# A change to a kernel

A Trainium2 kernel in Tile for eight cores. Each change is traced through the code before it is run; then its result is given, and at the end why.

## The reference

~~~python
import jax, jax.numpy as jnp
from jax import lax
import numpy as np
D_MODEL = 1024
BATCH = 1
SEQ = 1024
DEPTH = 1
D_MIX = D_MODEL
SB_HEADS = 8
SB_HEAD_DIM = 64
D_SB = SB_HEADS * SB_HEAD_DIM
D_RG = D_MIX - D_SB
RG_BLOCKS = 8
RG_BLOCK_DIM = D_RG // RG_BLOCKS
CONV_WIDTH = 4
RG_C = 8.0
D_IN_PROJ = 3 * D_SB + 2 * D_RG
Q_BLOCK = 128
PEER_HEADS = 8
PEER_N_KEYS = 128
PEER_N_EXPERTS = PEER_N_KEYS * PEER_N_KEYS
PEER_D_KEY = 256
PEER_HALF = PEER_D_KEY // 2
PEER_TOPK = 16
TOKEN_CHUNK = 128
EPS = 1e-6
kernel_name = "hymba_stickbreak_rglru_peer"
def rms_norm(x, g):
    xf = x.astype(jnp.float32)
    y = xf * lax.rsqrt(jnp.mean(xf * xf, axis=-1, keepdims=True) + EPS)
    return (y * g.astype(jnp.float32)).astype(x.dtype)
def stick_breaking_attention(q, k, v):
    B, H, S, Dh = q.shape
    nb = S // Q_BLOCK
    scale = Dh ** -0.5
    kpos = jnp.arange(S)
    def block(i):
        q_blk = lax.dynamic_slice_in_dim(q, i * Q_BLOCK, Q_BLOCK, axis=2)
        qpos = i * Q_BLOCK + jnp.arange(Q_BLOCK)
        causal = kpos[None, :] < qpos[:, None]
        z = jnp.einsum('bhqd,bhkd->bhqk', q_blk, k).astype(jnp.float32) * scale
        log_beta = jax.nn.log_sigmoid(z)
        log_one_minus = jnp.where(causal, jax.nn.log_sigmoid(-z), 0.0)
        suffix = lax.cumsum(log_one_minus, axis=3, reverse=True) - log_one_minus
        w = jnp.where(causal, jnp.exp(log_beta + suffix), 0.0)
        return jnp.einsum('bhqk,bhkd->bhqd', w.astype(v.dtype), v)
    out = lax.map(block, jnp.arange(nb))
    return out.transpose(1, 2, 0, 3, 4).reshape(B, H, S, Dh)
def causal_depthwise_conv(x, w, bias):
    S = x.shape[1]
    xp = jnp.pad(x, ((0, 0), (CONV_WIDTH - 1, 0), (0, 0)))
    y = xp[:, 0:S, :] * w[0]
    for j in range(1, CONV_WIDTH):
        y = y + xp[:, j:j + S, :] * w[j]
    return y + bias
def rg_lru(x, w_a, b_a, w_x, b_x, lam):
    B, S, C = x.shape
    xb = x.reshape(B, S, RG_BLOCKS, RG_BLOCK_DIM)
    r = jax.nn.sigmoid(jnp.einsum('bsni,nij->bsnj', xb, w_a).reshape(B, S, C) + b_a)
    i_gate = jax.nn.sigmoid(jnp.einsum('bsni,nij->bsnj', xb, w_x).reshape(B, S, C) + b_x)
    log_a = -RG_C * r.astype(jnp.float32) * jax.nn.softplus(-lam.astype(jnp.float32))
    a = jnp.exp(log_a)
    b = jnp.sqrt(-jnp.expm1(2.0 * log_a)) * (i_gate * x).astype(jnp.float32)
    def step(h, ab):
        a_t, b_t = ab
        h = a_t * h + b_t
        return h, h
    h0 = jnp.zeros((B, C), jnp.float32)
    _, hs = lax.scan(step, h0, (a.transpose(1, 0, 2), b.transpose(1, 0, 2)))
    return hs.transpose(1, 0, 2).astype(x.dtype)
def peer_ffn(x, w_query, sub_keys, expert_u, expert_v):
    B, S, D = x.shape
    T = B * S
    xt = x.reshape(T // TOKEN_CHUNK, TOKEN_CHUNK, D)
    def chunk(xc):
        q = jnp.einsum('td,dhk->thk', xc, w_query)
        q = q.reshape(TOKEN_CHUNK, PEER_HEADS, 2, PEER_HALF)
        s = jnp.einsum('thpk,hpnk->thpn', q, sub_keys).astype(jnp.float32)
        top_s, top_i = lax.top_k(s, PEER_TOPK)
        cand_s = top_s[:, :, 0, :, None] + top_s[:, :, 1, None, :]
        cand_i = top_i[:, :, 0, :, None] * PEER_N_KEYS + top_i[:, :, 1, None, :]
        cand_s = cand_s.reshape(TOKEN_CHUNK, PEER_HEADS, PEER_TOPK * PEER_TOPK)
        cand_i = cand_i.reshape(TOKEN_CHUNK, PEER_HEADS, PEER_TOPK * PEER_TOPK)
        best_s, best_pos = lax.top_k(cand_s, PEER_TOPK)
        idx = jnp.take_along_axis(cand_i, best_pos, axis=-1)
        g = jax.nn.softmax(best_s, axis=-1)
        u = jnp.take(expert_u, idx, axis=0)
        v = jnp.take(expert_v, idx, axis=0)
        act = jax.nn.gelu(jnp.einsum('td,thkd->thk', xc, u))
        return jnp.einsum('thk,thkd->td', (g * act).astype(v.dtype), v)
    y = lax.map(chunk, xt)
    return y.reshape(B, S, D)
def setup_float32(seed: int = 0) -> dict:
    key = jax.random.key(0)
    ks = jax.random.split(key, 24)
    f32 = jnp.float32
    def nrm(k, shape, scale):
        return jax.random.normal(k, shape, f32) * scale
    def gain(k, shape):
        return 1.0 + 0.02 * jax.random.normal(k, shape, f32)
    u_a = jax.random.uniform(ks[11], (DEPTH, D_RG), f32, 0.9, 0.999)
    a_base = u_a ** (1.0 / RG_C)
    rg_lambda = jnp.log(a_base) - jnp.log1p(-a_base)
    return {
        "x": jax.random.normal(ks[0], (BATCH, SEQ, D_MODEL), f32),
        "norm_mix": gain(ks[1], (DEPTH, D_MODEL)),
        "w_in": nrm(ks[2], (DEPTH, D_MODEL, D_IN_PROJ), D_MODEL ** -0.5),
        "q_norm": gain(ks[3], (DEPTH, SB_HEAD_DIM)),
        "k_norm": gain(ks[4], (DEPTH, SB_HEAD_DIM)),
        "conv_w": nrm(ks[5], (DEPTH, CONV_WIDTH, D_RG), CONV_WIDTH ** -0.5),
        "conv_b": nrm(ks[6], (DEPTH, D_RG), 0.01),
        "rg_w_a": nrm(ks[7], (DEPTH, RG_BLOCKS, RG_BLOCK_DIM, RG_BLOCK_DIM), RG_BLOCK_DIM ** -0.5),
        "rg_b_a": nrm(ks[8], (DEPTH, D_RG), 0.01),
        "rg_w_x": nrm(ks[9], (DEPTH, RG_BLOCKS, RG_BLOCK_DIM, RG_BLOCK_DIM), RG_BLOCK_DIM ** -0.5),
        "rg_b_x": nrm(ks[10], (DEPTH, D_RG), 0.01),
        "rg_lambda": rg_lambda,
        "out_norm_sb": gain(ks[12], (DEPTH, D_SB)),
        "out_norm_rg": gain(ks[13], (DEPTH, D_RG)),
        "w_out": nrm(ks[14], (DEPTH, D_MIX, D_MODEL), D_MIX ** -0.5),
        "norm_ffn": gain(ks[15], (DEPTH, D_MODEL)),
        "peer_w_query": nrm(ks[16], (DEPTH, D_MODEL, PEER_HEADS, PEER_D_KEY), D_MODEL ** -0.5),
        "peer_sub_keys": nrm(ks[17], (DEPTH, PEER_HEADS, 2, PEER_N_KEYS, PEER_HALF), PEER_HALF ** -0.5),
        "peer_u": nrm(ks[18], (DEPTH, PEER_N_EXPERTS, D_MODEL), D_MODEL ** -0.5),
        "peer_v": nrm(ks[19], (DEPTH, PEER_N_EXPERTS, D_MODEL), PEER_HEADS ** -0.5),
    }
def reference_float32(x, norm_mix, w_in, q_norm, k_norm, conv_w, conv_b, rg_w_a, rg_b_a,
              rg_w_x, rg_b_x, rg_lambda, out_norm_sb, out_norm_rg, w_out, norm_ffn,
              peer_w_query, peer_sub_keys, peer_u, peer_v):
    B, S, _ = x.shape
    for l in range(DEPTH):
        h = rms_norm(x, norm_mix[l])
        proj = jnp.einsum('bsd,de->bse', h, w_in[l])
        q = proj[:, :, 0:D_SB]
        k = proj[:, :, D_SB:2 * D_SB]
        v = proj[:, :, 2 * D_SB:3 * D_SB]
        x_rg = proj[:, :, 3 * D_SB:3 * D_SB + D_RG]
        g_rg = proj[:, :, 3 * D_SB + D_RG:D_IN_PROJ]
        def to_heads(t):
            return t.reshape(B, S, SB_HEADS, SB_HEAD_DIM).transpose(0, 2, 1, 3)
        qh = rms_norm(to_heads(q), q_norm[l])
        kh = rms_norm(to_heads(k), k_norm[l])
        o_sb = stick_breaking_attention(qh, kh, to_heads(v))
        o_sb = o_sb.transpose(0, 2, 1, 3).reshape(B, S, D_SB)
        x_rg = causal_depthwise_conv(x_rg, conv_w[l], conv_b[l])
        o_rg = rg_lru(x_rg, rg_w_a[l], rg_b_a[l], rg_w_x[l], rg_b_x[l], rg_lambda[l])
        o_rg = o_rg * jax.nn.gelu(g_rg)
        mixed = jnp.concatenate(
            [rms_norm(o_sb, out_norm_sb[l]), rms_norm(o_rg, out_norm_rg[l])], axis=-1)
        x = x + jnp.einsum('bse,ed->bsd', mixed, w_out[l])
        h = rms_norm(x, norm_ffn[l])
        x = x + peer_ffn(h, peer_w_query[l], peer_sub_keys[l], peer_u[l], peer_v[l])
    return x
_drawn_inputs = setup_float32
def setup_float32(seed=0):
    import zlib
    import numpy as np
    out = dict(_drawn_inputs(seed))
    spreads = {}
    factors = {'q_norm': 4.887,
     'k_norm': 5.635,
     'rg_b_a': 24.264,
     'rg_b_x': 8.0,
     'out_norm_sb': 10.563,
     'out_norm_rg': 10.247,
     'norm_ffn': 10.064}
    for name, (base, spread) in spreads.items():
        noise = np.random.default_rng([zlib.crc32(name.encode()), seed]).standard_normal(out[name].shape)
        drawn = base * np.exp(spread * noise) if base else spread * noise
        out[name] = __import__('jax').numpy.asarray(drawn.astype(out[name].dtype))
    for name, factor in factors.items():
        out[name] = (out[name] * factor).astype(out[name].dtype)
    return out
def setup_inputs():
    return {k: jnp.asarray(v).astype(jnp.bfloat16) for k, v in setup_float32(0).items()}
def reference(**inputs):
    out = reference_float32(**{k: v.astype(jnp.float32) for k, v in inputs.items()})
    return jax.tree.map(lambda v: v.astype(jnp.bfloat16), out)
~~~

## The kernel

This version passes the check below. Parts that the changes do not touch are left out, as marked.

~~~python
import concourse.bass as bass
import concourse.tile as tile
from concourse import mybir
from concourse.kernels.custom_comms import mesh
F32 = mybir.dt.float32
BF = mybir.dt.bfloat16
U32 = mybir.dt.uint32
ALU = mybir.AluOpType
ACT = mybir.ActivationFunctionType
AX = mybir.AxisListType
GROUPS = [list(range(8))]
ALL = ("core_a", "core_b", "hbm")
EPS = 1e-6
NEG = -1.0e9
def dbg(name, ap):
    pass
def input_shard_spec():
    return {
        "conv_w": (None, None, ALL),
        "conv_b": (None, ALL),
        "rg_w_a": (None, ALL, None, None),
        "rg_b_a": (None, ALL),
        "rg_w_x": (None, ALL, None, None),
        "rg_b_x": (None, ALL),
        "rg_lambda": (None, ALL),
        "peer_u": (None, ALL, None),
        "peer_v": (None, ALL, None),
    }
def kernel(tc, ins, outs):
    from contextlib import ExitStack
    with ExitStack() as es:
        _body(es, tc, ins, outs)
def _body(es, tc, ins, outs):
    nc = tc.nc
    V, S, G, T = nc.vector, nc.scalar, nc.gpsimd, nc.tensor
    out = outs[0]
    KB = 1024
    big = es.enter_context(tc.tile_pool(name="big", bufs=1))
    sm = es.enter_context(tc.tile_pool(name="sm", bufs=1))
    ps = es.enter_context(tc.tile_pool(name="ps", bufs=7, space=bass.MemoryType.PSUM))
    dr = es.enter_context(tc.tile_pool(name="dr", bufs=1, space=bass.MemoryType.DRAM))
    def bigt(shape, dt, off, name):
        return big.tile(shape, dt, offset=int(off * KB), name=name)
    def psum(shape=(128, 512), dt=F32):
        return ps.tile(list(shape), dt, name="pt", tag="pt")
    def psum1(shape):
        return ps.tile(list(shape), F32, name="po", tag="po", bufs=1)
    def powr(o, i, p):
        S.activation(out=o, in_=i, func=ACT.Ln)
        S.activation(out=o, in_=o, func=ACT.Exp, scale=p)
    pid = nc.sync.partition_id()
    pids = nc.scalar.partition_id()
    ENG = mybir.EngineType
    es.enter_context(tc.manual_schedule(engines={ENG.PE, ENG.Activation, ENG.DVE, ENG.Pool}))
    xT = bigt([128, 8, 1024], BF, 80, "xT")
    UT = [bigt([128, 8, 1024], BF, 16 * c, f"UT{c}") for c in range(2)]
# ... lines 57 to 60 left out
    def wload(q, p, g):
        q.dma_start(out=wdst[:, g], in_=wsrc[:, g, :, bass.ds(p * 64, 64)])
    def xload(k, q=nc.sync):
        q.dma_start_transpose(out=xT[:, k, :], in_=ins["x"][0][:, k * 128:(k + 1) * 128])
    wload(nc.scalar, pids, 0)
    wload(nc.scalar, pids, 1)
    cols = sm.tile([128, 16], BF, name="cols")
    xload(0)
    with nc.allow_non_contiguous_dma(reason="small vectors"):
        nc.sync.dma_start(out=cols[64:128, 0:1], in_=ins["k_norm"][0].rearrange("(p o) -> p o", o=1))
    for k in range(1, 8):
        xload(k)
    wload(nc.sync, pid, 2)
    wo = bigt([128, 8, 1024], BF, 64, "wo")
    nc.sync.dma_start(out=wo[0:64], in_=ins["w_out"][0, 0:512].rearrange("(r p) n -> p r n", p=64))
    nc.sync.dma_start(out=wo[64:128], in_=ins["w_out"][0, 512:1024].rearrange("(r p) n -> p r n", p=64))
    ksrc = ins["peer_sub_keys"][0].rearrange("h p n k -> (h p n) k")
    for c in range(2):
        nc.sync.dma_start_transpose(out=keysT[:, c * 8:(c + 1) * 8, :].rearrange("p a b -> p (a b)"), in_=ksrc[c * 1024:(c + 1) * 1024, :])
    def uload(c):
        for k in range(8):
            nc.sync.dma_start_transpose(out=UT[c][:, k, :], in_=ins["peer_u"][0][c * 1024:(c + 1) * 1024, k * 128:(k + 1) * 128])
    uload(0)
    gmix = sm.tile([128, 8], BF, name="gmix")
    gout = sm.tile([128, 8], BF, name="gout")
    wgate = sm.tile([128, 2, 64], BF, name="wgate")
    with nc.allow_non_contiguous_dma(reason="small vectors"):
        def c1(src):
            return src.rearrange("(p o) -> p o", o=1)
# ... lines 90 to 92 left out
    ident = sm.tile([128, 128], BF, name="ident")
    ones = sm.tile([128, 128], BF, name="ones")
    wrm = bigt([128, 512], BF, 141, "wrm")
    V.memset(wrm[:], 0.0)
    def warm(n):
        pt = psum()
        for _ in range(n):
            T.matmul(pt[:], wrm[:, 0:128], wrm[:], start=True, stop=True)
    def warm1(n):
        pt = psum1([128, 512])
        for _ in range(n):
            T.matmul(pt[:], wrm[:, 0:128], wrm[:], start=True, stop=True)
    tri = sm.tile([128, 128], BF, name="tri")
    cmask = sm.tile([128, 128], BF, name="cmask")
    bones = sm.tile([128, 128], BF, name="bones")
    cst = sm.tile([128, 4], F32, name="cst")
    pair = bigt([128, 128], F32, 191.5, "pair")
    one1 = sm.tile([1, 1], F32, name="one1")
# ... lines 111 to 115 left out
    bst = sm.tile([128, 2], BF, name="bst")
    mhalf = sm.tile([128, 8], F32, name="mhalf")
# ... lines 118 to 120 left out
    V.memset(bst[64:128, 1:2], 1.0 / 512)
    V.memset(cst[:, 0:1], EPS)
    V.memset(cst[:, 1:2], 1.0e-37)
    V.memset(cst[:, 2:3], 1.0)
    V.memset(cst[:, 3:4], 1.0e-19)
    V.memset(one1[:], 1.0)
    G.affine_select(out=ident[:], in_=ones[:], pattern=[[-1, 128]], compare_op=ALU.is_equal,
# ... lines 128 to 137 left out
    iota_b = sm.tile([128, 128], BF, name="iota_b")
# ... lines 139 to 153 left out
    def b3(t, n):
        return t[:].unsqueeze(2).broadcast_to([128, 8, n])
    PH = [slice(64, 128), slice(0, 64)]
    PG = [slice(0, 64), slice(64, 128)]
# ... lines 158 to 166 left out
    at = bigt([128, 512], F32, 156, "at")
    tt = bigt([128, 512], F32, 158, "tt")
    vv = bigt([128, 512], F32, 160, "vv")
    it = bigt([128, 512], BF, 162, "it")
    iy = bigt([128, 512], BF, 163, "iy")
# ... lines 172 to 179 left out
    sqb = bigt([128, 1024], BF, 186, "sqb")
    vt = bigt([128, 8, 64], BF, 188, "vt")
    exh = [bigt([128, 8, 64], BF, 189 + h, f"ex{h}") for h in range(2)]
    exf = [e[:].rearrange("p a b -> p (a b)") for e in exh]
    q2 = bigt([128, 1024], BF, 192, "q2")
    k2 = bigt([128, 1024], BF, 194, "k2")
    klo = bigt([128, 1024], BF, 196, "klo")
    G.memset(klo[64:128, :], 0.0)
    gmixf = sm.tile([128, 8], F32, name="gmixf")
    colsf = sm.tile([128, 16], F32, name="colsf")
    goutf = sm.tile([128, 8], F32, name="goutf")
    rcol = sm.tile([128, 8], F32, name="rcol")
    dg = sm.tile([128, 4, 64], BF, name="dg")
    spl = sm.tile([128, 4], F32, name="spl")
    H = [slice(0, 512), slice(512, 1024)]
    S.preload_act_table_set("natural_log_exp_and_others")
    V.tensor_copy(out=gmixf[:], in_=gmix[:])
    S.activation(out=sq[:, 0, :], in_=xT[:, 0, :], func=ACT.Square)
    for k0, k1 in ((0, 2), (2, 4), (4, 8)):
        K4 = slice(k0, k1)
        V.tensor_tensor(out=wqk32[:, K4], in0=wraw[:, K4, 0:128], in1=gmixf[:, K4].unsqueeze(2).broadcast_to([128, k1 - k0, 128]), op=ALU.mult)
        V.tensor_copy(out=wqkh[:, K4], in_=wqk32[:, K4])
        V.tensor_tensor(out=wqkl[:, K4], in0=wqk32[:, K4], in1=wqkh[:, K4], op=ALU.subtract)
    S.activation(out=sq[:, 1, :], in_=xT[:, 1, :], func=ACT.Square)
    pqk = [psum(), psum()]
    warm(14)
    pss = [psum(), psum()]
    def sqadd(o, i):
        V.tensor_tensor(out=sq[:, o, :], in0=sq[:, o, :], in1=sq[:, i, :], op=ALU.add)
    def qk(h, k):
        T.matmul(pqk[h][:], wqkh[:, k, :], xT[:, k, H[h]], start=k == 0, stop=False)
        T.matmul(pqk[h][:], wqkl[:, k, :], xT[:, k, H[h]], start=False, stop=k == 7)
    def pssmm(h):
        for i, o in enumerate((0, 7)):
            T.matmul(pss[h][:], ones[:], sq[:, o, H[h]], start=i == 0, stop=i == 1)
    for k in range(8):
        if 2 <= k < 8:
            S.activation(out=sq[:, k, :], in_=xT[:, k, :], func=ACT.Square)
        if k == 2:
            sqadd(0, 1)
        if k == 3:
            sqadd(2, 3)
            sqadd(0, 2)
        if k == 5:
            sqadd(4, 5)
        if k == 5:
            sqadd(0, 4)
        if k == 7:
            sqadd(0, 6)
            V.tensor_copy(out=colsf[:, 0:1], in_=cols[:, 0:1])
            V.tensor_copy(out=colsf[:, 2:10], in_=cols[:, 2:10])
            V.tensor_scalar(out=colsf[0:64, 0:1], in0=colsf[0:64, 0:1], scalar1=0.125, scalar2=None, op0=ALU.mult)
            V.tensor_scalar(out=spl[:, 0:1], in0=colsf[:, 9:10], scalar1=-1.0, scalar2=None, op0=ALU.mult)
            V.tensor_tensor(out=spl[:, 1:2], in0=spl[:, 0:1], in1=colsf[:, 9:10], op=ALU.min)
            S.activation(out=spl[:, 1:2], in_=spl[:, 1:2], func=ACT.Exp)
            S.activation(out=spl[:, 1:2], in_=spl[:, 1:2], func=ACT.Ln, bias=cst[:, 2:3])
        qk(0, k)
        if k >= 1:
            qk(1, k - 1)
    pssmm(0)
    qk(1, 7)
    G.tensor_tensor(out=wvgx[:, :, 128:192], in0=wraw[:, :, 192:256], in1=b3(gmixf, 64), op=ALU.mult)
    V.tensor_tensor(out=wvgx[:, :, 192:256], in0=wraw[:, :, 256:320], in1=b3(gmixf, 64), op=ALU.mult)
    G.tensor_copy(out=wvgx[:, :, 64:128], in_=wvgx[:, :, 192:256])
    G.tensor_tensor(out=wvgx[:, :, 0:64], in0=wraw[:, :, 128:192], in1=b3(gmixf, 64), op=ALU.mult)
    S.activation(out=sqb[:, H[0]], in_=pqk[0][:], func=ACT.Square)
    def rroww(h):
        S.activation(out=rrow[:, H[h]], in_=pss[h][:], func=ACT.Ln, scale=1.0 / 1024, bias=cst[:, 0:1])
        S.activation(out=rrow[:, H[h]], in_=rrow[:, H[h]], func=ACT.Exp, scale=-0.5)
    def eroww(h):
        V.tensor_scalar(out=erow[:, H[h]], in0=pss[h][:], scalar1=EPS / 1024, scalar2=EPS * EPS, op0=ALU.mult, op1=ALU.add)
    def rqkw(h):
        V.scalar_tensor_tensor(out=rqk[:, H[h]], in0=pq[h][:], scalar=1.0 / 64, in1=erow[:, H[h]], op0=ALU.mult, op1=ALU.add)
    S.activation(out=sqb[:, H[1]], in_=pqk[1][:], func=ACT.Square)
    pq = [psum(), psum()]
    T.matmul(pq[0][:], bones[:], sqb[:, H[0]], start=True, stop=True)
    pssmm(1)
    T.matmul(pq[1][:], bones[:], sqb[:, H[1]], start=True, stop=True)
    eroww(0)
    S.activation(out=rrow[:, H[0]], in_=pss[0][:], func=ACT.Ln, scale=1.0 / 1024, bias=cst[:, 0:1])
    rqkw(0)
    powr(rqk[:, H[0]], rqk[:, H[0]], -0.5)
    eroww(1)
    rqkw(1)
    S.activation(out=rrow[:, H[0]], in_=rrow[:, H[0]], func=ACT.Exp, scale=-0.5)
    rroww(1)
    powr(rqk[:, H[1]], rqk[:, H[1]], -0.5)
    S.preload_act_table_set("sigmoid_and_others")
    def dgj(js):
        for j in js:
            for h in range(2):
                G.tensor_scalar(out=dg[PH[h], j, :], in0=ident[PH[h], PH[h]], scalar1=colsf[PH[h], 2 + j:3 + j], scalar2=None, op0=ALU.mult)
    dgj(range(3))
    G.memset(gxb[0][:, 0:4], 0.0)
    pgx = [psum(), psum()]
    for h in range(2):
        if h:
            prc = psum1([128, 8])
            for a in range(8):
                for i, o in enumerate((0, 7)):
                    T.matmul(prc[:, a:a + 1], sq[:, o, a * 128:(a + 1) * 128], ones[:, 0:1], start=i == 0, stop=i == 1)
        for k in range(8):
            T.matmul(pgx[h][:], wvgx[:, k, 64 + 64 * h:192 + 64 * h], xT[:, k, H[h]], start=k == 0, stop=k == 7)
    def qkhl(h):
        V.scalar_tensor_tensor(out=qkn[:, H[h]], in0=pqk[h][:], scalar=colsf[:, 0:1], in1=rqk[:, H[h]], op0=ALU.mult, op1=ALU.mult)
        V.tensor_copy(out=k2[64:128, H[h]], in_=qkn[64:128, H[h]])
        G.tensor_copy(out=k2[0:64, H[h]], in_=qkn[64:128, H[h]])
        V.tensor_copy(out=q2[0:64, H[h]], in_=qkn[0:64, H[h]])
        G.tensor_tensor(out=klo[0:64, H[h]], in0=qkn[64:128, H[h]], in1=k2[64:128, H[h]], op=ALU.subtract)
        V.tensor_tensor(out=q2[64:128, H[h]], in0=qkn[0:64, H[h]], in1=q2[0:64, H[h]], op=ALU.subtract)
    qkhl(0)
    dgj(range(3, 4))
    for h in range(2):
        V.tensor_tensor(out=gxb[h][:, 4:516], in0=pgx[h][:], in1=rrow[:, H[h]], op=ALU.mult)
    V.tensor_scalar(out=rcol[:], in0=prc[:], scalar1=1.0 / 1024, scalar2=EPS, op0=ALU.mult, op1=ALU.add)
    V.tensor_copy(out=gxb[1][0:64, 0:4], in_=gxb[0][64:128, 512:516])
    def wofold(a, b):
        for r in range(a, b):
            V.tensor_scalar(out=wo[:, r, :], in0=wo[:, r, :], scalar1=goutf[:, r:r + 1], scalar2=None, op0=ALU.mult)
    blk = []
    off = 0
    for h in range(2):
        for j in reversed(range(4 * h + 4)):
            q0 = max(j * 128, h * 512)
            n = (h + 1) * 512 - q0
            blk.append((h, j, q0, n, off))
            off += n
    s_f = s_z[:].rearrange("p a b -> p (a b)")
    l_f = lhi[:].rearrange("p a b -> p (a b)")
    b_f = beta[:].rearrange("p a b -> p (a b)")
    po = {}
    rgp = {}
    zt = {}
    def zmm(b):
        h, j, q0, n, o = blk[b]
        pt = zt[b] = psum()
        diag = j * 128 >= h * 512
        T.matmul(pt[:, 0:n], k2[:, j * 128:(j + 1) * 128], q2[:, q0:q0 + n], start=True, stop=False)
        T.matmul(pt[:, 0:n], klo[:, j * 128:(j + 1) * 128], q2[:, q0:q0 + n], start=False, stop=not diag)
        if diag:
            T.matmul(pt[:, 0:128], ident[:], cmask[:], start=False, stop=True)
    def sig(b):
        h, j, q0, n, o = blk[b]
        S.activation(out=s_f[:, o:o + n], in_=zt[b][:, 0:n], func=ACT.Sigmoid, scale=-1.0)
        G.tensor_scalar(out=b_f[:, o:o + n], in0=s_f[:, o:o + n], scalar1=-1.0, scalar2=1.0, op0=ALU.mult, op1=ALU.add)
    def sigs(lo, hi):
        for b in range(lo, hi):
            sig(b)
    gf = bigt([128, 512], F32, 174, "gf")
    def garga(r):
        g_ = gxb[r][PG[r], 4:516]
        V.scalar_tensor_tensor(out=gu[PG[r]], in0=g_, scalar=2 * 0.7978845608028654 * 0.044715, in1=g_, op0=ALU.mult, op1=ALU.mult)
    def gargb(r):
        g_ = gxb[r][PG[r], 4:516]
        V.scalar_tensor_tensor(out=gu[PG[r]], in0=gu[PG[r]], scalar=2 * 0.7978845608028654, in1=g_, op0=ALU.add, op1=ALU.mult)
    for b in range(3):
        zmm(b)
    sigs(0, 3)
    G.tensor_tensor(out=rcol[:], in0=rcol[:], in1=mhalf[:], op=ALU.pow)
    garga(0)
    garga(1)
    gargb(0)
    gargb(1)
    V.tensor_scalar(out=spl[:, 0:1], in0=spl[:, 0:1], scalar1=0.0, scalar2=spl[:, 1:2], op0=ALU.max, op1=ALU.add)
    V.tensor_scalar(out=spl[:, 2:3], in0=spl[:, 0:1], scalar1=4.0, scalar2=None, op0=ALU.mult)
    V.tensor_scalar(out=spl[:, 3:4], in0=spl[:, 0:1], scalar1=-8.0, scalar2=None, op0=ALU.mult)
    pt = psum()
    for r in range(2):
        for jj in range(4):
            T.matmul(pt[PH[r]], dg[PH[r], jj, :], gxb[r][PH[r], 1 + jj:1 + jj + 512], start=jj == 0, stop=jj == 3)
    S.activation(out=yb[:], in_=pt[:], func=ACT.Identity, bias=colsf[:, 6:7])
    zmm(3)
    sig(3)
    for i, dst in ((0, rt), (1, it)):
        pt = psum()
        for r in range(2):
            T.matmul(pt[PH[r]], wgate[PH[r], i, :], yb[PH[r]], start=True, stop=True)
        S.activation(out=dst[:], in_=pt[:], func=ACT.Sigmoid, bias=colsf[:, 7 + i:8 + i])
    S.activation(out=tt[:], in_=rt[:], func=ACT.Tanh, scale=spl[:, 2:3])
    S.activation(out=gu[:], in_=gu[:], func=ACT.Sigmoid)
    S.preload_act_table_set("natural_log_exp_and_others")
    vps = []
    for h in range(2):
        vps.append(psum([128, 4, 64]))
        for a in range(4):
            for k in range(8):
                T.matmul(vps[h][:, a, :], xT[:, k, (4 * h + a) * 128:(4 * h + a + 1) * 128], wvgx[:, k, 0:64], start=k == 0, stop=k == 7)
    warm1(9)
    qkhl(1)
    V.tensor_tensor(out=iy[:], in0=it[:], in1=yb[:], op=ALU.mult)
    for r in range(2):
        G.tensor_tensor(out=gf[PH[r]], in0=gu[PG[r]], in1=gxb[r][PG[r], 4:516], op=ALU.mult)
    for h in range(2):
        V.tensor_tensor(out=vt[:, 4 * h:4 * h + 4, :], in0=vps[h][:], in1=rcol[:, 4 * h:4 * h + 4].unsqueeze(2).broadcast_to([128, 4, 64]), op=ALU.mult)
    V.tensor_copy(out=goutf[:], in_=gout[:])
    wofold(0, 3)
    lsum = {}
    state = {}
    lnsz = {0: 768, 3: 512, 4: 384, 6: 384, 7: 512, 8: 512, 9: 512, 10: 1024}
    def ln_blk(b):
        if b not in lnsz:
            return
        o, n = blk[b][4], lnsz[b]
        S.activation(out=l_f[:, o:o + n], in_=s_f[:, o:o + n], func=ACT.Ln, bias=cst[:, 1:2])
    def lblk(b):
        return l_f[:, blk[b][4]:blk[b][4] + blk[b][3]]
    def ls_blk(b):
        if b == 6:
# ... lines 388 to 398 left out
        V.tensor_tensor(out=t[:], in0=lblk(b), in1=lsum[b - 1], op=ALU.add)
        lsum[b] = t[:]
    def mm_blk(b):
        h, j, q0, n, o = blk[b]
        pt = psum()
        late = [lblk(e) for e in (range(b) if h == 0 else range(4, b if b < 8 else 4))]
        if b > 7:
            late.append(lsum[b - 1])
        T.matmul(pt[:, 0:n], tri[:], lblk(b), start=True, stop=not late)
        for i, l in enumerate(late):
            T.matmul(pt[:, n - l.shape[1]:n], ones[:], l, start=False, stop=i == len(late) - 1)
        state[b] = pt
    def ex_blk(b):
        exp_blk(b)
        mul_blk(b)
    def exp_blk(b):
        h, j, q0, n, o = blk[b]
        pt = state[b]
        state[b] = et = bigt([128, 512], BF, 132 + b % 5, f"et{b}")
        S.activation(out=et[:, 0:n], in_=pt[:, 0:n], func=ACT.Exp)
    def mul_blk(b):
        h, j, q0, n, o = blk[b]
        et = state[b]
        V.tensor_tensor(out=b_f[:, o:o + n], in0=b_f[:, o:o + n], in1=et[:, 0:n], op=ALU.mult)
    def av_blk(b):
        h, j, q0, n, o = blk[b]
        if h not in po:
            po[h] = psum1([64, 512])
            if n < 512:
                T.matmul(po[h][:], vt[:, 0, :], wrm[:], start=True, stop=False)
        T.matmul(po[h][:, 512 - n:512], vt[:, j, :], b_f[:, o:o + n], start=j == 4, stop=j == 0)
        if j == 0:
            S.copy(out=exf[h][0:64, :], in_=po[h][:])
    mxh = [bigt([128, 8, 64], BF, (142, 193)[h], f"mx{h}") for h in range(2)]
    osq = [bigt([128, 8, 64], BF, (143, 195)[h], f"osq{h}") for h in range(2)]
    x1h = [bigt([128, 512], F32, 176 + 2 * h, f"x1{h}") for h in range(2)]
    hnh = [bigt([128, 512], BF, 180 + h, f"hn{h}") for h in range(2)]
    xownh = [bigt([128, 512], BF, 182 + h, f"xown{h}") for h in range(2)]
    gffr = bigt([128, 512], BF, 184, "gffr")
    x1rh = [bigt([128, 4, 128], F32, 186 + 2 * h, f"x1r{h}") for h in range(2)]
    hT = bigt([128, 2, 8, 64], BF, 196, "hT")
    rdg = bigt([128, 2, 128], BF, 143.5, "rdg") if False else sm.tile([128, 2, 128], BF, name="rdg")
    hAh = [bigt([128, 8, 8, 64], BF, 144 + 8 * h, f"hA{h}") for h in range(2)]
    st = [sm.tile([128, 8], F32, name=f"st{h}") for h in range(2)]
    CP = [slice(0, 64), slice(64, 128)]
    wq = bigt([128, 8, 2048], BF, 32, "wq")
    WQ0 = 6
    wqs = ins["peer_w_query"][0].rearrange("(k p) h e -> p k (h e)", p=128)
    for c in range(2):
        nc.sync.dma_start(out=gffr[CP[c], :], in_=ins["norm_ffn"][0, c * 512:(c + 1) * 512].partition_broadcast(64))
    for h in range(2):
        nc.sync.dma_start(out=xownh[h][:], in_=ins["x"][0, bass.ds(pid * 64 + h * 512, 64), :].rearrange("t (c n) -> c t n", c=2))
    nc.sync.dma_start(out=wq[:, 0:WQ0, 0:1024], in_=wqs[:, 0:WQ0, 0:1024])
    dp = {}
    Q = [slice(0, 256), slice(256, 512)]
    def a2a(h):
        mesh.tile_mesh_alltoall_device(tc, mxh[h][:], exh[h][:], replica_groups=GROUPS, stream="a")
    def d_a(h, mid=None):
        V.tensor_tensor(out=osq[h][:], in0=mxh[h][:], in1=mxh[h][:], op=ALU.mult)
        if mid:
            mid()
        pn = psum([128, 2])
        for c in range(2):
            for r in range(8):
                T.matmul(pn[CP[c], :], osq[h][:, r, :], bst[:], start=r == 0, stop=r == 7)
        p12 = dp[h] = [[psum([128, 256]) for _ in range(2)] for _ in range(2)]
        for i, n in enumerate(Q):
            for r in range(8):
                for g in range(2):
                    for c in range(2):
                        T.matmul(p12[i][g][CP[c], :], mxh[h][PG[g], r, :], wo[PG[g], r, c * 512 + n.start:c * 512 + n.stop], start=r == 0, stop=r == 7)
        t = st[h]
        V.tensor_scalar(out=t[:, 4:6], in0=pn[:], scalar1=EPS, scalar2=None, op0=ALU.add)
        G.tensor_tensor(out=t[:, 4:6], in0=t[:, 4:6], in1=mhalf[:, 0:2], op=ALU.pow)
    def d_b(h, mid=None):
        xt_ = bigt([128, 512], F32, 170, f"xt{h}")
        jk = bigt([128, 512], F32, 172, f"jk{h}")
        p12, t = dp[h], st[h]
        for i, n in enumerate(Q):
            V.scalar_tensor_tensor(out=xt_[:, n], in0=p12[i][0][:], scalar=t[:, 4:5], in1=xownh[h][:, n], op0=ALU.mult, op1=ALU.add)
            V.scalar_tensor_tensor(out=x1h[h][:, n], in0=p12[i][1][:], scalar=t[:, 5:6], in1=xt_[:, n], op0=ALU.mult, op1=ALU.add)
            S.activation(out=jk[:, n], in_=x1h[h][:, n], func=ACT.Square, accum_out=t[:, i:i + 1])
            if i == 0:
                V.tensor_tensor(out=hnh[h][:, n], in0=x1h[h][:, n], in1=gffr[:, n], op=ALU.mult)
                if mid:
                    mid()
    def d_c(h, mid=None):
        t = st[h]
        pn = psum([128, 1])
        for i in range(2):
            T.matmul(pn[:], pair[:], t[:, i:i + 1], start=i == 0, stop=i == 1)
            if i == 0 and mid:
                mid()
        V.tensor_scalar(out=t[:, 3:4], in0=pn[:], scalar1=EPS, scalar2=None, op0=ALU.add)
        G.tensor_tensor(out=t[:, 3:4], in0=t[:, 3:4], in1=mhalf[:, 0:1], op=ALU.pow)
    def d_g(h):
        for n in Q[1:]:
            V.tensor_tensor(out=hnh[h][:, n], in0=x1h[h][:, n], in1=gffr[:, n], op=ALU.mult)
    def d_d(h):
        r = st[h][:, 3:4]
        V.tensor_scalar(out=rdg[:, 0, :], in0=ident[:], scalar1=r, scalar2=None, op0=ALU.mult)
        V.scalar_tensor_tensor(out=rdg[:, 1, :], in0=ident[:], scalar=r, in1=rdg[:, 0, :], op0=ALU.mult, op1=ALU.subtract)
        for a in range(2):
            pt = psum([128, 2, 128])
            for k in range(2):
                for i in range(2):
                    T.matmul(pt[:, k, :], hnh[h][:, (2 * a + k) * 128:(2 * a + k + 1) * 128], rdg[:, i, :], start=i == 0, stop=i == 1)
            V.tensor_copy(out=hT[:, h].rearrange("p (c k) t -> p k c t", c=2)[:, 2 * a:2 * a + 2], in_=pt[:].rearrange("p k (c t) -> p k c t", c=2))
    xds = []
    def resid(h):
        V.tensor_scalar(out=x1h[h][:, 0:1], in0=x1h[h][:, 0:1], scalar1=1.0, scalar2=None, op0=ALU.mult)
        xd = dr.tile([64, 1024], F32, name=f"xd{h}")
        for c in range(2):
            nc.sync.dma_start(out=xd[:, H[c]], in_=x1h[h][CP[c], :])
        if h == 0:
            nc.sync.dma_start(out=x1rh[h][:], in_=xd[:, :].rearrange("(m p) (f n) -> (p f) m n", m=4, f=8))
        else:
            nc.sync.dma_start(out=x1rh[h][:, 0:3, :], in_=xd[0:48, :].rearrange("(m p) (f n) -> (p f) m n", m=3, f=8))
        xds.append(xd)
    def ag(h):
        mesh.tile_mesh_allgather_device(tc, hAh[h][:].rearrange("p r k t -> p r (k t)"), hT[:, h].rearrange("p k t -> p (k t)"),
                                        "R p f -> S P R f".replace("P", "p"), replica_groups=GROUPS, stream="b")
    def wqload(a, b, c):
        V.memset(wq[:, a:b, 1024 * c:1024 * c + 1], 0.0)
        nc.sync.dma_start(out=wq[:, a:b, 1024 * c:1024 * c + 1024], in_=wqs[:, a:b, 1024 * c:1024 * c + 1024])
    qT = bigt([128, 16, 128], BF, 80, "qT")
    qps = {}
    def qmm(h, c, bs=range(8)):
        if (h, c) not in qps:
            qps[h, c] = psum([128, 8, 64])
        pt = qps[h, c]
        for b in bs:
            hp = c * 8 + b
            for k in range(8):
                T.matmul(pt[:, b, :], wq[:, k, hp * 128:(hp + 1) * 128], hT[:, h, k, :], start=k == 0, stop=k == 7)
    def qcopy(h, c):
        S.copy(out=qT[:, c * 8:c * 8 + 8, h * 64:(h + 1) * 64], in_=qps[h, c][:])
    def qproj(h, c):
        qmm(h, c)
        qcopy(h, c)
    NB = len(blk)
    S.activation(out=at[:], in_=rt[:], func=ACT.Exp, scale=spl[:, 3:4])
    S.activation(out=vv[:], in_=tt[:], func=ACT.Ln, bias=cst[:, 3:4])
    V.scalar_tensor_tensor(out=gi[:], in0=at[:], scalar=1.0, in1=iy[:], op0=ALU.add, op1=ALU.mult)
    ln_blk(0)
    for b in range(3):
        mm_blk(b)
    zmm(4)
    zmm(5)
    S.activation(out=vv[:], in_=vv[:], func=ACT.Exp, scale=0.5)
    V.tensor_tensor(out=vv[:], in0=gi[:], in1=vv[:], op=ALU.mult)
    ln_blk(3)
    mm_blk(3)
    zmm(6)
    wofold(3, 4)
    V.tensor_tensor_scan(out=tt[PH[0]], data0=at[PH[0]], data1=vv[PH[0]], initial=0.0, op0=ALU.mult, op1=ALU.add)
    ex_blk(0)
    ex_blk(1)
    av_blk(0)
    ex_blk(2)
    av_blk(1)
    ex_blk(3)
    V.tensor_tensor(out=exf[0][64:128, :], in0=tt[PH[0]], in1=gf[PH[0]], op=ALU.mult)
    V.tensor_copy(out=mxh[0][:, 0, 0:8], in_=UT[0][:, :, 1023])
    av_blk(2)
    av_blk(3)
    S.preload_act_table_set("sigmoid_and_others")
    a2a(0)
    wofold(4, 8)
    V.tensor_copy(out=spl[0:64, 1:2], in_=tt[64:128, 511:512])
    V.tensor_tensor_scan(out=tt[PH[1]], data0=at[PH[1]], data1=vv[PH[1]], initial=spl[0:64, 1:2], op0=ALU.mult, op1=ALU.add)
    for b in range(7, 12):
        zmm(b)
    warm1(3)
    sigs(4, 7)
    d_a(0, lambda: (wqload(WQ0, 8, 0), wqload(0, 6, 1)))
    sigs(7, 12)
    S.preload_act_table_set("natural_log_exp_and_others")
    ln_blk(4)
    warm1(2)
    for b in range(4, 6):
        mm_blk(b)
    d_b(0, lambda: ln_blk(6))
    d_g(0)
    ls_blk(6)
    d_c(0, lambda: (mm_blk(6), warm1(1)))
    ln_blk(7)
    exp_blk(4)
    exp_blk(5)
    ls_blk(7)
    warm1(2)
    mm_blk(7)
    d_d(0)
    ag(0)
    ln_blk(8)
# ... lines 594 to 608 left out
    for b in range(8, 12):
        ex_blk(b)
    for b in (7, 4, 5, 6):
        av_blk(b)
    V.tensor_tensor(out=exf[1][64:128, :], in0=tt[PH[1]], in1=gf[PH[1]], op=ALU.mult)
    V.tensor_copy(out=iota_b[:], in_=iota_i[:])
    A = bigt([128, 8, 16, 8, 16], BF, 112, "A")
    ups = {}
    order = [(h, c * 8 + i) for c in range(2) for h in range(2) for i in range(8)]
    def umm(g):
        half, i = order[g]
        pt = ups[g] = psum([128, 8, 64])
        for k in range(8):
            T.matmul(pt[:], UT[i // 8][:, k, (i % 8) * 128:(i % 8 + 1) * 128], hAh[half][:, :, k, :], start=k == 0, stop=k == 7)
    def ugelu(g):
        half, i = order[g]
        S.activation(out=A[:, half * 4:half * 4 + 4, i].rearrange("p m r t -> p r m t"),
                     in_=ups[g][:].rearrange("p r (m t) -> p r m t", m=4), func=ACT.Gelu_apprx_tanh)
    def ugroup(g):
        umm(g)
        ugelu(g)
    qcopy(0, 0)
    for b in range(8, 12):
        av_blk(b)
    a2a(1)
    qproj(0, 1)
    ugroup(0)
    V.tensor_copy(out=st[0][:, 0:4], in_=hAh[0][:, 0, 0, 0:4])
# ... lines 637 to 649 left out
    V.tensor_copy(out=st[1][:, 0:4], in_=hAh[1][:, 0, 0, 0:4])
    V.tensor_copy(out=hT[:, 1, 0, 0:4], in_=hT[:, 1, 0, 0:4])
    V.memset(UT[1][:, :, 0:1], 0.0)
    uload(1)
    resid(1)
    s_sb = bigt([128, 16, 128], F32, 160, "s_sb")
    for c in range(4):
        pt = psum([128, 4, 128])
        for b in range(4):
            hp = c * 4 + b
            T.matmul(pt[:, b, :], qT[:, hp, :], keysT[:, hp, :], start=True, stop=True)
        S.copy(out=s_sb[:, c * 4:c * 4 + 4, :], in_=pt[:])
    dbg("s", s_sb[:])
    top = bigt([128, 16, 16], F32, 168, "top")
# ... lines 664 to 678 left out
    gz = sm.tile([128, 8], F32, name="gz")
    G.tensor_copy(out=iota_e[:], in_=iota_b[:].unsqueeze(2).broadcast_to([128, 128, 16]))
    def top16(n, src, val, ind, rest):
        for g in range(0, n, 2):
            pr = [(g + i, rest[i]) for i in range(2)]
            for i, _ in pr:
                V.max(out=val[:, i, 0:8], in_=src[:, i, :])
            for i, _ in pr:
                V.max_index(out=ind[:, i, 0:8], in_max=val[:, i, 0:8], in_values=src[:, i, :])
            for i, o in pr:
                V.match_replace(out=o[:], in_to_replace=val[:, i, 0:8], in_values=src[:, i, :], imm_value=-3.0e38)
            for i, o in pr:
                V.max(out=val[:, i, 8:16], in_=o[:])
            for i, o in pr:
                V.max_index(out=ind[:, i, 8:16], in_max=val[:, i, 8:16], in_values=o[:])
    def topk():
        top16(16, s_sb, top, idx, [bigt([128, 128], F32, 174.5 + 0.5 * i, f"s2_{i}") for i in range(2)])
        G.tensor_copy(out=idx_e[:], in_=idx[:].unsqueeze(3).broadcast_to([128, 16, 16, 16]))
        topv = top[:].rearrange("p (h two) k -> p h two k", two=2)
        V.tensor_tensor(out=cand[:, :, 0:16], in0=topv[:, :, 1, :], in1=topv[:, :, 0, 0:1].broadcast_to([128, 8, 16]), op=ALU.add)
        V.tensor_tensor(out=cand[:, :, 16:24], in0=topv[:, :, 0, 8:16], in1=topv[:, :, 1, 0:1].broadcast_to([128, 8, 8]), op=ALU.add)
        V.tensor_tensor(out=cand[:, :, 24:80].rearrange("p h (a b) -> p h a b", b=8),
                        in0=topv[:, :, 0, 1:8].unsqueeze(3).broadcast_to([128, 8, 7, 8]),
                        in1=topv[:, :, 1, 0:8].unsqueeze(2).broadcast_to([128, 8, 7, 8]), op=ALU.add)
        top16(8, cand, best, pos, [bigt([128, 80], F32, 174.5 + 0.5 * i, f"c2_{i}") for i in range(2)])
    def lookup():
        V.tensor_tensor(out=ge[:], in0=best[:], in1=best[:, :, 0:1].broadcast_to([128, 8, 16]), op=ALU.subtract)
        S.activation(out=ge[:], in_=ge[:], func=ACT.Exp)
        V.tensor_scalar(out=dec[:, 0], in0=pos[:], scalar1=3, scalar2=None, op0=ALU.logical_shift_right)
        V.tensor_scalar(out=dec[:, 1], in0=pos[:], scalar1=7, scalar2=None, op0=ALU.bitwise_and)
        V.tensor_copy(out=decb[:], in_=dec[:])
        V.tensor_scalar(out=dt[:, 0], in0=decb[:, 0], scalar1=2.0, scalar2=8.0, op0=ALU.is_equal, op1=ALU.mult)
        V.tensor_scalar(out=dt[:, 1], in0=decb[:, 0], scalar1=1.0, scalar2=8.0, op0=ALU.is_equal, op1=ALU.mult)
        V.scalar_tensor_tensor(out=dt[:, 2], in0=dt[:, 0], scalar=0.125, in1=decb[:, 1], op0=ALU.mult, op1=ALU.mult)
        V.tensor_tensor(out=dt[:, 1], in0=dt[:, 1], in1=decb[:, 1], op=ALU.add)
        V.tensor_tensor(out=ab[:, :, 1, :], in0=dt[:, 1], in1=dt[:, 2], op=ALU.subtract)
        V.tensor_scalar(out=decb[:, 0], in0=decb[:, 0], scalar1=-2.0, scalar2=0.0, op0=ALU.add, op1=ALU.max)
        V.tensor_tensor(out=dt[:, 0], in0=dt[:, 0], in1=decb[:, 0], op=ALU.add)
        V.tensor_tensor(out=ab[:, :, 0, :], in0=dt[:, 0], in1=dt[:, 2], op=ALU.add)
        abv = ab[:].rearrange("p h x k -> p (h x) k")
        V.tensor_tensor(out=eq[:], in0=iota_e[:, 0:16, :].unsqueeze(1).broadcast_to([128, 16, 16, 16]),
                        in1=abv.unsqueeze(2).broadcast_to([128, 16, 16, 16]), op=ALU.is_equal)
        V.tensor_tensor(out=eq[:], in0=eq[:], in1=idx_e[:], op=ALU.mult)
# ... lines 722 to 726 left out
        V.tensor_reduce(out=gz[:], in_=ge[:], axis=AX.X, op=ALU.add)
        V.reciprocal(out=gz[:], in_=gz[:])
        V.tensor_tensor(out=gb[:].rearrange("p (h k) -> p h k", h=8), in0=ge[:], in1=gz[:].unsqueeze(2).broadcast_to([128, 8, 16]), op=ALU.mult)
        dbg("ij", ij[:])
        dbg("ge", gb[:])
    def ijg_t():
        pt = psum([128, 3, 128], BF)
        T.transpose(pt[:, 0, :], ij[:, 0].rearrange("p h k -> p (h k)"), ident[:])
        T.transpose(pt[:, 1, :], ij[:, 1].rearrange("p h k -> p (h k)"), ident[:])
        T.transpose(pt[:, 2, :], gb[:], ident[:])
        V.tensor_copy(out=ijg[:], in_=pt[:])
    oh = {}
    def onehot(c):
        ohj = bigt([128, 128, 16], BF, 32 + 8 * (c % 2), f"ohj{c}")
        ohi = bigt([128, 128, 16], BF, 36 + 8 * (c % 2), f"ohi{c}")
        ts = slice(c * 16, (c + 1) * 16)
        def row(x):
            return ijg[:, x, ts].unsqueeze(1).broadcast_to([128, 128, 16])
        V.tensor_tensor(out=ohj[:], in0=iota_e[:], in1=row(1), op=ALU.is_equal)
        V.tensor_tensor(out=ohi[:], in0=iota_e[:], in1=row(0), op=ALU.is_equal)
        V.tensor_tensor(out=ohi[:], in0=ohi[:], in1=row(2), op=ALU.mult)
        oh[c] = (ohj, ohi)
    wsb = {}
    wrb = {}
    def wmat(c):
# ... lines 752 to 756 left out
        for t4 in range(4):
            pt = psum([128, 4, 128])
            for t_ in range(4):
                tl = t4 * 4 + t_
                T.matmul(pt[:, t_, :], ohj[:, :, tl], ohi[:, :, tl], start=True, stop=True)
            o = (c % 2) * 16 + t4 * 4
            S.copy(out=wsb[m][:, :, :, o:o + 4].rearrange("p s i t -> p t (s i)"), in_=pt[:])
    def wexch(m):
        if m == 0:
            V.tensor_copy(out=wrb[0][:, 0, 0, 0:8], in_=UT[1][:, :, 1023])
        mesh.tile_mesh_alltoall_device(tc, wrb[m][:].rearrange("p s i t -> p s (i t)"), wsb[m][:].rearrange("p s i t -> p s (i t)"),
                                       replica_groups=GROUPS, stream="a")
    def hmul(mu):
        m, u = mu // 2, mu % 2
        V.tensor_tensor(out=A[:, mu], in0=A[:, mu],
                        in1=wrb[m][:, :, :, u * 16:(u + 1) * 16].rearrange("p r i t -> p i r t"), op=ALU.mult)
    def vmm(mu):
        pts = [psum(), psum()]
        for i in range(16):
            lt = A[:, mu, i].rearrange("p r t -> p (r t)")
            for h in range(2):
                T.matmul(pts[h][:], lt, Vt[:, i, h * 512:(h + 1) * 512], start=i == 0, stop=i == 15)
        return pts
    def vred(mu, pts):
        y = bigt([128, 1024], BF, 182 + 2 * (mu % 2), f"y{mu}")
        V.tensor_copy(out=y[:, 0:512], in_=pts[0][:])
        S.copy(out=y[:, 512:1024], in_=pts[1][:])
        red = sm.tile([128, 128], BF, name="red", tag="red", bufs=2)
        mesh.tile_mesh_reducescatter_device(tc, red[:], y[:], "R (S p) (f n) -> S (p f) n", sizes={"f": 8, "p": 16},
                                            replica_groups=GROUPS)
        return red
    def outv(mu):
        return out[0][(mu // 4) * 512:(mu // 4 + 1) * 512].rearrange("(r m p) d -> m r p d", r=8, m=4)[mu % 4]
    def vout(mu, red):
        fin = sm.tile([128, 128], BF, name="fin", tag="fin", bufs=2)
        V.tensor_tensor(out=fin[:], in0=red[:], in1=x1rh[mu // 4][:, mu % 4, :], op=ALU.add)
        gat = dr.tile([8, 128, 128], BF, name=f"gat{mu}")
        mesh.tile_mesh_allgather_device(tc, gat[:, :, :], fin[:], "R q n -> S R q n", replica_groups=GROUPS, stream="c")
        nc.sync.dma_start(out=outv(mu), in_=gat[:, :, :].rearrange("r (p f) n -> r p (f n)", f=8))
    def wstep(c):
        wmat(c)
        if c % 2:
            wexch(c // 2)
# ... lines 800 to 803 left out
    for i in range(0, 16, 4):
        nc.sync.dma_start(out=Vt[:, i:i + 4, :], in_=vsrc[:, i:i + 4, :])
    for g in range(5, 16):
        ugroup(g)
# ... lines 808 to 845 left out
    V.memset(x1l[:, 0:1], 0.0)
    nc.sync.dma_start(out=x1l[:], in_=xds[1][48:64, :])
    with nc.allow_low_precision(reason="sums of one 1 and zeros"):
        V.tensor_reduce(out=sel[:], in_=ident[:].rearrange("q (r p) -> q p r", r=8), axis=AX.X, op=ALU.add)
    def fsend(h, fin):
        gat = bigt([16, 8, 512], BF, 16 + 8 * h, f"gath{h}")
        mesh.tile_mesh_allgather_device(tc, gat[:], fin[:], "R p n -> S p R n", replica_groups=GROUPS, stream="c")
        nc.sync.dma_start(out=outv(7)[:, :, H[h]].rearrange("r p n -> p r n"), in_=gat[:])
    def vcols(a, b):
        pt = psum()
        for i in range(16):
            T.matmul(pt[:, 0:b - a], A[:, 7, i].rearrange("p r t -> p (r t)"), Vt[:, i, a:b], start=i == 0, stop=i == 15)
        return pt
    pt = vcols(0, 512)
    vout(6, reds[6])
    V.tensor_copy(out=y[:, 0:512], in_=pt[:])
    red = bigt([16, 512], BF, 2, "redh")
    mesh.tile_mesh_reducescatter_device(tc, red[:], y[:, 0:512], "R (S p) n -> S p n", sizes={"p": 16}, replica_groups=GROUPS)
    pt = vcols(512, 768)
    V.tensor_copy(out=x1p[:, 0, :], in_=x1l[:, 512:1024])
    V.tensor_tensor(out=x1p[:, 1, :], in0=x1l[:, 512:1024], in1=x1p[:, 0, :], op=ALU.subtract)
    V.tensor_copy(out=y[:, 512:768], in_=pt[:, 0:256])
    fin = bigt([16, 512], BF, 4, "finh")
    V.tensor_tensor(out=fin[:], in0=red[:], in1=x1l[:, 0:512], op=ALU.add)
    fsend(0, fin)
    pt = vcols(768, 1024)
    V.tensor_copy(out=y[:, 768:1024], in_=pt[:, 0:256])
    rx = bigt([128, 512], BF, 3, "rx")
    mesh.tile_mesh_alltoall_device(tc, rx[:], y[:, 512:1024], "R (S p) n -> S (R p) n", sizes={"p": 16}, replica_groups=GROUPS, stream="a")
    fin = bigt([16, 512], BF, 5, "finl")
    fps = [psum([16, 256]) for _ in Q]
    for f, n in zip(fps, Q):
        for i in range(2):
            T.matmul(f[:], ident[0:16, 0:16], x1p[:, i, n], start=i == 0, stop=False)
    for f, n, e in zip(fps, Q, (V.tensor_copy, S.copy)):
        T.matmul(f[:], sel[:], rx[:, n], start=False, stop=True)
        e(out=fin[:, n], in_=f[:])
    fsend(1, fin)
~~~

## The check

Each version is built for the chip and then run in the instruction-level simulator with its race detector on. The run must end, and the outputs must be finite and agree with the reference within bounds. A version can fail by a data race, a semaphore race, a deadlock, NaN or inf, wrong values, a read of memory that it has not written, or a refusal by the build. The simulator fills memory that was never written with NaN and refuses most reads of bytes that still belong to an earlier tile. Tile gives a tile its slot at its first write; tiles of one tag take their slots in the order in which the code first writes them, while other ready work may be reordered; a deadlock over slots is found when the kernel is built.

## Change 1, to the kernel above

~~~diff
--- before.py
+++ after.py
@@ -231,8 +231,6 @@
             V.tensor_scalar(out=colsf[0:64, 0:1], in0=colsf[0:64, 0:1], scalar1=0.125, scalar2=None, op0=ALU.mult)
             V.tensor_scalar(out=spl[:, 0:1], in0=colsf[:, 9:10], scalar1=-1.0, scalar2=None, op0=ALU.mult)
             V.tensor_tensor(out=spl[:, 1:2], in0=spl[:, 0:1], in1=colsf[:, 9:10], op=ALU.min)
-            S.activation(out=spl[:, 1:2], in_=spl[:, 1:2], func=ACT.Exp)
-            S.activation(out=spl[:, 1:2], in_=spl[:, 1:2], func=ACT.Ln, bias=cst[:, 2:3])
         qk(0, k)
         if k >= 1:
             qk(1, k - 1)
@@ -264,6 +262,8 @@
     S.activation(out=rrow[:, H[0]], in_=rrow[:, H[0]], func=ACT.Exp, scale=-0.5)
     rroww(1)
     powr(rqk[:, H[1]], rqk[:, H[1]], -0.5)
+    S.activation(out=spl[:, 1:2], in_=spl[:, 1:2], func=ACT.Exp)
+    S.activation(out=spl[:, 1:2], in_=spl[:, 1:2], func=ACT.Ln, bias=cst[:, 2:3])
     S.preload_act_table_set("sigmoid_and_others")
     def dgj(js):
         for j in js:
@@ -332,9 +332,9 @@
     def gargb(r):
         g_ = gxb[r][PG[r], 4:516]
         V.scalar_tensor_tensor(out=gu[PG[r]], in0=gu[PG[r]], scalar=2 * 0.7978845608028654, in1=g_, op0=ALU.add, op1=ALU.mult)
-    for b in range(3):
+    for b in range(2):
         zmm(b)
-    sigs(0, 3)
+    sigs(0, 2)
     G.tensor_tensor(out=rcol[:], in0=rcol[:], in1=mhalf[:], op=ALU.pow)
     garga(0)
     garga(1)
@@ -348,13 +348,15 @@
         for jj in range(4):
             T.matmul(pt[PH[r]], dg[PH[r], jj, :], gxb[r][PH[r], 1 + jj:1 + jj + 512], start=jj == 0, stop=jj == 3)
     S.activation(out=yb[:], in_=pt[:], func=ACT.Identity, bias=colsf[:, 6:7])
-    zmm(3)
-    sig(3)
+    zmm(2)
+    sig(2)
     for i, dst in ((0, rt), (1, it)):
         pt = psum()
         for r in range(2):
             T.matmul(pt[PH[r]], wgate[PH[r], i, :], yb[PH[r]], start=True, stop=True)
         S.activation(out=dst[:], in_=pt[:], func=ACT.Sigmoid, bias=colsf[:, 7 + i:8 + i])
+    zmm(3)
+    sig(3)
     S.activation(out=tt[:], in_=rt[:], func=ACT.Tanh, scale=spl[:, 2:3])
     S.activation(out=gu[:], in_=gu[:], func=ACT.Sigmoid)
     S.preload_act_table_set("natural_log_exp_and_others")
@@ -429,6 +431,26 @@
         T.matmul(po[h][:, 512 - n:512], vt[:, j, :], b_f[:, o:o + n], start=j == 4, stop=j == 0)
         if j == 0:
             S.copy(out=exf[h][0:64, :], in_=po[h][:])
+    ph = {}
+    def av_half(b, c):
+        h, j, q0, n, o = blk[b]
+        c0 = c.start
+        if c0 not in ph:
+            ph[c0] = psum([64, 256]) if c0 else psum1([64, 256])
+            T.matmul(ph[c0][:], vt[:, 0, :], wrm[:, 0:256], start=True, stop=False)
+        a = max(512 - n, c0)
+        if a < c.stop:
+            T.matmul(ph[c0][:, a - c0:256], vt[:, j, :], b_f[:, o + a - 512 + n:o + c.stop - 512 + n], start=False, stop=j == 0)
+    def last_blk(b):
+        h, j, q0, n, o = blk[b]
+        pt = state[b]
+        et = bigt([128, 512], BF, 132 + b % 5, f"et{b}")
+        for c in Q:
+            S.activation(out=et[:, c], in_=pt[:, c], func=ACT.Exp)
+            V.tensor_tensor(out=b_f[:, o + c.start:o + c.stop], in0=b_f[:, o + c.start:o + c.stop], in1=et[:, c], op=ALU.mult)
+            av_half(b, c)
+        for c in Q:
+            S.copy(out=exf[h][0:64, c], in_=ph[c.start][:])
     mxh = [bigt([128, 8, 64], BF, (142, 193)[h], f"mx{h}") for h in range(2)]
     osq = [bigt([128, 8, 64], BF, (143, 195)[h], f"osq{h}") for h in range(2)]
     x1h = [bigt([128, 512], F32, 176 + 2 * h, f"x1{h}") for h in range(2)]
@@ -443,12 +465,13 @@
     CP = [slice(0, 64), slice(64, 128)]
     wq = bigt([128, 8, 2048], BF, 32, "wq")
     WQ0 = 6
+    WQ1 = 3
     wqs = ins["peer_w_query"][0].rearrange("(k p) h e -> p k (h e)", p=128)
     for c in range(2):
         nc.sync.dma_start(out=gffr[CP[c], :], in_=ins["norm_ffn"][0, c * 512:(c + 1) * 512].partition_broadcast(64))
     for h in range(2):
         nc.sync.dma_start(out=xownh[h][:], in_=ins["x"][0, bass.ds(pid * 64 + h * 512, 64), :].rearrange("t (c n) -> c t n", c=2))
-    nc.sync.dma_start(out=wq[:, 0:WQ0, 0:1024], in_=wqs[:, 0:WQ0, 0:1024])
+    nc.sync.dma_start(out=wq[:, 0:WQ1, 0:1024], in_=wqs[:, 0:WQ1, 0:1024])
     dp = {}
     Q = [slice(0, 256), slice(256, 512)]
     def a2a(h):
@@ -540,28 +563,28 @@
     S.activation(out=at[:], in_=rt[:], func=ACT.Exp, scale=spl[:, 3:4])
     S.activation(out=vv[:], in_=tt[:], func=ACT.Ln, bias=cst[:, 3:4])
     V.scalar_tensor_tensor(out=gi[:], in0=at[:], scalar=1.0, in1=iy[:], op0=ALU.add, op1=ALU.mult)
+    S.activation(out=vv[:], in_=vv[:], func=ACT.Exp, scale=0.5)
     ln_blk(0)
     for b in range(3):
         mm_blk(b)
     zmm(4)
     zmm(5)
-    S.activation(out=vv[:], in_=vv[:], func=ACT.Exp, scale=0.5)
     V.tensor_tensor(out=vv[:], in0=gi[:], in1=vv[:], op=ALU.mult)
+    V.tensor_copy(out=mxh[0][:, 0, 0:8], in_=UT[0][:, :, 1023])
     ln_blk(3)
     mm_blk(3)
     zmm(6)
-    wofold(3, 4)
     V.tensor_tensor_scan(out=tt[PH[0]], data0=at[PH[0]], data1=vv[PH[0]], initial=0.0, op0=ALU.mult, op1=ALU.add)
+    V.memset(wq[:, WQ1:WQ0, 0:1], 0.0)
+    nc.sync.dma_start(out=wq[:, WQ1:WQ0, 0:1024], in_=wqs[:, WQ1:WQ0, 0:1024])
+    V.tensor_tensor(out=exf[0][64:128, :], in0=tt[PH[0]], in1=gf[PH[0]], op=ALU.mult)
     ex_blk(0)
     ex_blk(1)
-    av_blk(0)
     ex_blk(2)
-    av_blk(1)
-    ex_blk(3)
-    V.tensor_tensor(out=exf[0][64:128, :], in0=tt[PH[0]], in1=gf[PH[0]], op=ALU.mult)
-    V.tensor_copy(out=mxh[0][:, 0, 0:8], in_=UT[0][:, :, 1023])
-    av_blk(2)
-    av_blk(3)
+    for b in range(3):
+        for c in Q:
+            av_half(b, c)
+    last_blk(3)
     S.preload_act_table_set("sigmoid_and_others")
     a2a(0)
     wofold(4, 8)
~~~

### Trace

1. The hunks in order.
- The `spl` Exp and Ln pair moves from the `k == 7` branch to just before the sigmoid table preload. It touches `spl[:, 1:2]` and `cst`.
- `zmm`/`sig` of block 2 move after the convolution, and those of block 3 after the gates (tag "pt").
- `av_half` and `last_blk` are new. They use `ph`, one "po" tile and one "pt" tile of [64,256], `et3`, `b_f` and `exf`.
- `WQ1 = 3`: the first `wq` load shrinks to rows 0:3.
- In the main sequence, the `vv` Exp and the `mxh[0]` copy move up, `wofold(3, 4)` goes, and a memset and load of `wq` rows 3:6 come in. The `exf[0][64:128]` product moves up, and the AV loop becomes halves plus `last_blk(3)`.

2. Can `spl` be used before its new writer? The V `min` writes `spl[:, 1:2]` at k == 7, before the two activations. The first reader is V's `spl[:, 0:1] ... scalar2=spl[:, 1:2]`, after the `garg` calls. The new site is still before `S.preload_act_table_set("sigmoid_and_others")`, so Exp and Ln run under the natural_log_exp set. The Trainium skill's ScalarE page says that set holds both. Values are unchanged.

3. Does block 2 or 3 get an operand or a slot too late? Blocks 0 to 3 are (j, q0, n, o) = (3,384,128,0), (2,256,256,128), (1,128,384,384), (0,0,512,768). All read `k2`, `klo` and `q2` in columns 0:512, which `qkhl(0)` writes. The "pt" order becomes z0, z1, conv, z2, gate, gate, z3, vps0, vps1. Each up to z3 has its ACT consumer immediately after it, and only `pqk[1]` is held from before until `qkhl(1)`. Seven slots suffice. `tt` and `gu` still have their sources. `ln_blk(0)` covers 0:768 (128+256+384), all written by `sig` 0 to 2. This closes.

4. `av_half` by hand, with `Q` = 0:256 and 256:512; `Q` is bound before any call.
- b=0, c=0: allocates `ph[0]` from "po" and starts it with `wrm` zeros; a = max(384, 0) = 384, not below 256, so no further matmul.
- b=0, c=1: allocates `ph[256]` from "pt"; a = 384, output 128:256, source o+0 : o+128. Widths agree.
- b=1: the first half has a = 256 and is skipped; the second writes 0:256 from o : o+256.
- b=2: first half a = 128, output 128:256, source o : o+128; second half 0:256 from o+128 : o+384.
- b=3: both halves are full, and j == 0 gives `stop=True`.
The start covers all 256 columns, so later adds land on zeros plus products. The two tiles are in different banks, so neither start clears the other's bits. `vt` is written by V before this, and `wrm` by the early memset. The sums equal the old ones.

5. Does the eighth "pt" tile deadlock? Live before it: mm0, mm1, mm2, z4, z5, mm3, z6, which is seven. `ph[256]` comes next. mm0's last reader is `exp_blk(0)`, earlier on ACT, and needs nothing from `ph`. Its slot frees. Then z7 to z9 take the slots of mm1, mm2, mm3 and z10 takes that of `ph[256]`, freed by the `S.copy` in `last_blk`. z11 needs z4, which `sig(4)` reads on ACT without depending on z11. No cycle. The "po" slot: `prc` and the `warm1` tile were finished earlier, and `ph[0]` is copied out before the later `warm1(3)`.

6. `last_blk(3)`: `et` sits at 132+3 = 135 KiB, the same place and name as `ex_blk(3)` used, and `ex_blk(3)` is no longer called, so there is one tile. Both halves are written before they are multiplied. The two copies fill `exf[0][0:64, 0:512]`. The lower half of the partitions, 64:128, is written by the moved V product from `tt[PH[0]]` just after its scan, and `gf` was written earlier by Pool. So `a2a(0)` finds `exh[0]` complete.

7. The `mxh[0]` copy moves up by part of the V stream. Its source, `UT[0]` column 1023, comes from `uload(0)`, and Tile tracks that dependency. Its bytes at 142 KiB adjoin `wrm`, which is 1 KiB at 141, so they do not overlap. The regions of `s_z`, `lhi` and `beta` are in lines left out.

8. `wq` rows: first 0:3 in columns 0:1024, then 3:6 by the new DMA, then `wqload(6, 8, 0)`, `wqload(0, 6, 1)`. The first three together cover 0:8 of the first 1024 columns before `qmm(0, 0)`. The memset is on column 0 of rows 3:6 and the DMA then overwrites it, ordered by Tile. No hole here. The `vv` Exp also keeps its Ln before it and the V multiply after it.

9. What did `wofold(3, 4)` do, and is it replaced? `wofold(a, b)` multiplies `wo[:, r, :]` by `goutf[:, r:r + 1]` for r in a..b-1. Before: (0,3), (3,4), (4,8) cover r = 0 to 7 once each. After: `wofold(0, 3)` gives r = 0, 1, 2 and `wofold(4, 8)` gives 4 to 7. No added line of the diff scales r = 3. Could a left-out line do it? Those in `ls_blk` and the gap after `ag(0)` run after `d_a(0)`, which already reads `wo[PG[g], r, ...]` for all r, and the diff adds nothing there. Those before the definition of `wofold` cannot call it, and `goutf` is only written just before `wofold(0, 3)`.

10. Size of the effect: `wo` row 3 is finite and loaded, but lacks the output norm gain. `out_norm_sb` is scaled by 10.563 and `out_norm_rg` by 10.247 around 1, so the contribution of 64 attention and 64 recurrent channels is about ten times too small. Each token's mixer output loses roughly an eighth of its variance, an error of about a third of its spread. It enters `x1h`, hence the residual, and through `hT` the expert selection. Nothing later divides it out: `bst` and `osq` norm the unscaled mix only.

11. Weighing: the new PSUM halves, slots and split load close on the printed lines. The missing fold of row 3 is certain on every schedule, reads only written finite data, and raises no race or hang. The forecast is a run to the end with values outside the bounds.

Verdict before the run: it gives wrong values (chance of passing: 3 in 100).

### Result

The version gave wrong values.

~~~text
AssertionError: relative error 5.470289e-01 > 2e-2
assert 0.5470288744763633 < 0.02
~~~

## Trying a fix

Steps 9 and 10 found this fault: the printed folds cover `r` 0 to 2 and 4 to 7, so `wo` row 3 lacks its gain of about ten. The check's relative error 0.547 against 0.02 fits that finite error. The change's deletion of `wofold(3, 4)` set it off; row 3 needs one fold before `d_a(0)`.

~~~diff
--- before.py
+++ after.py
@@ -588,5 +588,5 @@
     S.preload_act_table_set("sigmoid_and_others")
     a2a(0)
-    wofold(4, 8)
+    wofold(3, 8)
     V.tensor_copy(out=spl[0:64, 1:2], in_=tt[64:128, 511:512])
     V.tensor_tensor_scan(out=tt[PH[1]], data0=at[PH[1]], data1=vv[PH[1]], initial=spl[0:64, 1:2], op0=ALU.mult, op1=ALU.add)
~~~

`wofold(0, 3)` and `wofold(3, 8)` scale rows 0 to 7 once each, before `d_a(0)` reads them. The fold adds one VectorE instruction at a place where four of the same kind already stand, with no new tile or semaphore. The remaining risk is a second fault hidden by the first, in the half-width PSUM groups, the slots of tag "pt" or the moved load of `wq`; steps 4, 5 and 8 closed those on the printed lines. Chance of passing: 88 in 100.

The patched version passed the check.

The run confirms that folding row 3 again brings the values within the bounds; the patched version was not run on a chip. The patch cures the fault and keeps the rest of the change. It gives up only the earlier place of row 3's fold, which now stands after `a2a(0)` beside those of rows 4 to 7. The same call at its old place, before the scan, would also precede `d_a(0)`.

## Why change 1 failed

The deciding rule comes from the code: each row of `wo` is multiplied by its column of `goutf` exactly once before `d_a` reads it. Before the change the three calls (0,3), (3,4) and (4,8) met end to end and kept that rule. The message gives only the total error, not the share of the residual and of the expert choice. A chip would compute the same wrong product, since the program itself omits the multiply (not run).

The trace in hindsight. Step 9 decided it by recounting the `wofold` ranges, and step 10 followed the gap to finite wrong values. The patched version's pass shows that the split halves, slots and `wq` loads of steps 4, 5 and 8 hold in the check. Step 7 left the placements of `s_z`, `lhi` and `beta` to omitted lines.

To carry over. When a change removes or moves one call of a helper that covers an index range piece by piece, add up the ranges of the remaining calls and confirm that every index is still covered once before its first reader.
